# A change to a kernel

A Trainium2 kernel in raw Bass. Each change is traced through the code before it is run; then its result is given, and at the end why.

## The inputs

From the reference program:

~~~python
D_MODEL = 1024
BATCH = 1
SEQ = 128
DEPTH = 2
DEC_BATCH = 1
DEC_SEQ = 256
PAST_LEN = 128
GRID_W = 64
D_CONV = 512
CONV_K = 31
N_HEADS = 8
QK_NOPE = 64
QK_ROPE = 32
QK_DIM = QK_NOPE + QK_ROPE
V_DIM = 64
Q_LORA = 256
KV_LORA = 128
N_GROUPS = 4
EXPERTS_PER_GROUP = 4
N_EXPERTS = N_GROUPS * EXPERTS_PER_GROUP
TOP_K_IN_GROUP = 2
D_EXPERT = 256
ROPE_BASE = 10000.0
Q_BLOCK = 128
EPS = 1e-6
IN_W = 2 * D_CONV + Q_LORA + KV_LORA + QK_ROPE + 2 * D_MODEL
kernel_name = 'hybrid_conv_mla_hmoe_diffusion_step'
~~~

The reference program's inputs, by name, type and shape:

~~~text
x_prompt: float32 [1, 128, 1024]
x_sample: float32 [1, 256, 1024]
cache_ckv: float32 [1, 2, 128, 128]
cache_krope: float32 [1, 2, 128, 32]
c: float32 [1, 1024]
c_ctx: float32 [1024]
w_ada: float32 [2, 1024, 6144]
b_ada: float32 [2, 6144]
norm1: float32 [2, 1024]
w_in: float32 [2, 1024, 3488]
q_lora_norm: float32 [2, 256]
w_uq: float32 [2, 256, 768]
kv_lora_norm: float32 [2, 128]
w_ukv: float32 [2, 128, 1024]
q_norm: float32 [2, 96]
k_norm: float32 [2, 96]
w_o: float32 [2, 512, 1024]
conv_dw: float32 [2, 31, 512]
conv_dw_b: float32 [2, 512]
conv_ln_g: float32 [2, 512]
conv_ln_b: float32 [2, 512]
w_pw2: float32 [2, 512, 1024]
w_out: float32 [2, 1024, 1024]
norm2: float32 [2, 1024]
w_group: float32 [2, 1024, 4]
b_group: float32 [2, 4]
w_expert: float32 [2, 1024, 16]
b_expert: float32 [2, 16]
w1: float32 [2, 16, 1024, 256]
w3: float32 [2, 16, 1024, 256]
w2: float32 [2, 16, 256, 1024]
~~~

## The kernel

This version passes the check below. Parts that the changes do not touch are left out, as marked.

~~~python
from contextlib import ExitStack
import numpy as np
import concourse.bass as bass
from concourse import mybir
F32 = mybir.dt.float32
I32 = mybir.dt.int32
F32R = mybir.dt.float32r
ALU = mybir.AluOpType
ACT = mybir.ActivationFunctionType
AX_X = mybir.AxisListType.X
P = 128
LAYERS = 2
D = 1024
KD = D // P
CTX, LAT, PAST = 128, 256, 128
TOK = CTX + LAT
TT = TOK // P
# ... lines 18 to 30 left out
GROUPS, EPG = 4, 4
EXPERTS = GROUPS * EPG
# ... lines 33 to 37 left out
Z_W = U_W - 2 * HALF
# ... lines 39 to 41 left out
ADA_UNITS = 6 * D * KD // UNIT
ADA_FIRST = 2 * D * KD // UNIT
ADA_COLS = UNIT // KD
FIRST_STEPS = ADA_FIRST // 2
# ... lines 46 to 51 stand in the diff
def pre_stream(l):
    ada = iter([("ada", n) for n in range(ADA_FIRST, ADA_UNITS)])
    if l == 0:
        out = []
# ... lines 56 to 83 left out
PAIR = 2
# ... lines 85 to 112 left out
NR = GROUPS + EXPERTS
C_ID, C_ONE, C_TRI, C_SLOT, C_FOLD, C_ROPE, C_ORD, C_ADA = 0, 128, 256, 384, 512, 544, 544 + 64, 544 + 68
# ... lines 115 to 117 left out
QUAD = 32
QUADS = P // QUAD
# ... lines 120 to 174 left out
def pre_jobs():
    jobs = []
    def add(name, index, taker, bank=None):
        if bank is None:
            bank = add.next
            add.next = (add.next + 1) % add.banks
        jobs.append((name, index, bank, taker))
    add.next, add.banks = 1, ADA_BANK
# ... lines 183 to 216 left out
    add.next, add.banks = 0, ADA_BANK
    for c in range(KD):
        add("wo", c, "dve")
    add("srow", 0, "act")
# ... lines 221 to 230 stand in the diff
        add("hrow", c, "dve", 5 + c % 2 if c < KD - 1 else 0)
    add("rank", 0, "dve", 3)
    return jobs
JOBS = pre_jobs()
# ... lines 235 to 237 left out
TAKEN = {}
# ... lines 239 to 245 left out
def build(nc, wpre, wmoe, x0, cond, par_in, const_in, x_out, ckv_out, kr_out):
    ctx = ExitStack()
    with ctx:
# ... lines 249 to 279 left out
        rs = place("rs", Z_W, at=rs_at)
# ... lines 281 to 288 left out
        eps = place("eps", 2)
        counts = place("counts", 2 * LAYERS + 1, I32)
        rounds, before = counts[0:1, 0:LAYERS], counts[0:1, LAYERS:2 * LAYERS + 1]
# ... lines 292 to 295 left out
        XW = TOK + 2
        gates_at = region(2 * KD * TOK + 2 * KD)
        xa = v3(place("xa", KD * XW, at=gates_at + 4 * KD * TOK), KD)
        lrow = place("lrow", XW, at=gates_at)
# ... lines 300 to 366 left out
        at = [0]
# ... lines 368 to 372 left out
        lat_r = sm(6)
# ... lines 374 to 377 left out
        lg = v3(head_ss, TT)
# ... lines 379 to 396 left out
        pos = sm(TT)
# ... lines 398 to 411 left out
        ps = ctx.enter_context(nc.psum_tensor("ps", [P, 8, 512], F32))
        ident = const[:, C_ID:C_ID + P]
        ones = const[:, C_ONE:C_ONE + P]
        tri = const[:, C_TRI:C_TRI + P]
        slot_no = const[:, C_SLOT:C_SLOT + P]
        fold = const[:, C_FOLD:C_FOLD + QUAD]
# ... lines 418 to 422 left out
        route_w = pf("route_w").rearrange("p (c n) -> p c n", c=KD)
# ... lines 424 to 462 left out
        psum_full = sem("psum_full")
        taken = {"act": sem("psum_taken_by_act"), "dve": sem("psum_taken_by_dve")}
        sq_ready = sem("sq_ready")
        root_spread = sem("root_spread")
# ... lines 467 to 485 left out
        merged = sem("merged")
# ... lines 487 to 489 left out
        routed = sem("routed")
        ckv_stored = sem("ckv_stored")
        pick_ready = sem("pick_ready")
        pickT_full = sem("pickT_full")
# ... lines 494 to 525 left out
        def passes(eng, l):
            settle(eng)
            return eng.value_load(rounds[0:1, l:l + 1], min_val=1, max_val=3)
        def wait_full(eng, l, name, index=0):
            eng.wait_ge(psum_full, l * len(FULL_JOBS) + (FULL[(name, index)] + 1))
        def wait_taken(eng, l, name, index=0):
            who, n = TAKEN[(name, index)]
            eng.wait_ge(taken[who], l * N_TAKEN[who] + (n + 1))
# ... lines 534 to 539 left out
        def ps_of(name, index=0):
            return ps[:, JOBS[JOB[(name, index)]][2], :]
# ... lines 542 to 545 left out
        def make_hi(eng, l, base, use16, n):
# ... lines 547 to 551 left out
            nc.scalar.activation(w_hi[place_of(n)], slot(pre_slot(l, at)), ACT.Copy).then_inc(split_hi, 1)
# ... lines 553 to 560 left out
        def _(sp):
# ... lines 562 to 565 left out
            for l in range(LAYERS):
# ... lines 567 to 581 left out
                def experts(i, pair, layers_first=False):
                    split_base = splits_before(sp, l, i)
                    for m in range(PAIR_UNITS):
# ... lines 585 to 589 left out
                        sp.dma_start(slot(at), wmoe[l, pair, m]).then_inc(w_landed[at], 16)
# ... lines 591 to 593 left out
                sp.wait_ge(routed, l + 1)
# ... lines 595 to 608 left out
        def _(pool):
            pool.dma_start(par, par_in[0]).then_inc(par_loaded, 16)
            for l in range(LAYERS):
# ... lines 612 to 627 left out
                if l < LAYERS - 1:
                    pool.wait_ge(routed, l + 1)
                    pool.dma_start(par, par_in[l + 1]).then_inc(par_loaded, 16)
        @block.tensor
        def _(pe):
            mm = nc.tensor.matmul
# ... lines 634 to 651 left out
            def split_product(out, lhs, rhs, start=True, stop=True, await_chunk=None):
                n = len(lhs)
                for i, ((lh, ll), (rh, rl)) in enumerate(zip(lhs, rhs)):
                    if await_chunk is not None:
                        await_chunk(i)
# ... lines 657 to 680 left out
            for l in range(LAYERS):
# ... lines 682 to 684 left out
                def begin(name, index=0, source=None):
                    j = JOB[(name, index)]
                    bank = JOBS[j][2]
                    earlier = [(n, i) for n, i, b, _ in JOBS[:j] if b == bank][-1:] + ([source] if source else [])
                    last = {TAKEN[e][0]: e for e in sorted(earlier, key=lambda e: TAKEN[e][1])}
                    for e in last.values():
                        wait_taken(pe, l, *e)
                    return ps[:, bank, :]
# ... lines 693 to 722 left out
                    if n == end - 1:
                        m.then_inc(ada_full, 1)
                    held.append(raw_used)
                def square_sum():
# ... lines 727 to 742 stand in the diff
                    else:
                        wait_made(pe, base, SPLIT_AT[("lat", c // 4)])
                    n = place_of(SPLIT_AT[("lat", c // 4)])
                    a = c % 4 * LAT_W
                    w = [(w_hi[n][:, a:a + LAT_W], w_lo[n][:, a:a + LAT_W])]
                    pe.wait_ge(h_ready, l * KD + (c + 1))
                    for t in range(TT):
                        m = split_product(outs[t][:, 0:LAT_W], pairs(h_hi, h_lo, KD, t * P, (t + 1) * P)[c:c + 1],
                                          w, start=(c == 0), stop=(c == KD - 1))
                        if c == KD - 1:
                            m.then_inc(psum_full, 1)
                    if c % 4 == 3:
                        held.append(split_used)
                if l == 0:
# ... lines 757 to 761 left out
                    outs = [begin("lat", t) for t in range(TT)]
# ... lines 763 to 783 left out
                for c in range(KC):
                    w = split_unit("glu", c, KD)
                    for half, name in enumerate(("glu_a", "glu_b")):
                        out = begin(name, c)
                        split_product(out[:, 0:TOK], w(half * P, (half + 1) * P), tokens).then_inc(psum_full, 1)
# ... lines 789 to 791 left out
                    if c == LATT_AFTER:
                        for n in range(3):
                            out = begin("latT", n, source=("lat", TT - 1))
                            transposes(out, [cq[:, t, n * P:(n + 1) * P] if n < 2 else ckv[:, t, :] for t in range(TT)]
                                       ).then_inc(psum_full, 1)
# ... lines 797 to 799 left out
                for tap in range(TAPS):
                    for j in range(QUADS):
# ... lines 802 to 804 left out
                        if tap == TAPS - 1:
                            m.then_inc(psum_full, 1)
                w = raw_unit("uq", 0)
                for j in range(2 * TT):
# ... lines 809 to 811 left out
                    product(out[:, 0:n], [cqT[:, c, t * P:(t + 1) * P] for c in range(2)],
                            [w[:, c * H * QK + half * n:c * H * QK + (half + 1) * n] for c in range(2)]
                            ).then_inc(psum_full, 1)
                held.append(raw_used)
                w = raw_unit("ukv", 0)
                for t in range(KT):
                    for half, name in enumerate(("k", "v")):
                        out = begin(name, t, source=("latT", 2))
                        product(out[:, 0:512], [ckvT[:, t * P:(t + 1) * P]], [w[:, half * 512:(half + 1) * 512]]
                                ).then_inc(psum_full, 1)
                held.append(raw_used)
                out = begin("csum")
                wait_taken(pe, l, "cpart", QUADS - 1)
                for j in range(QUADS):
                    m = mm(out[QUAD * j:QUAD * (j + 1), 0:Z_W], fold, conv_parts[:, j, :], start=True, stop=True)
                m.then_inc(psum_full, 1)
                for c in range(KD):
                    w = split_unit("gate", c, KD)
                    for half in range(2):
                        out = begin("gate", 2 * c + half)
                        split_product(out[:, 0:TOK], w(half * P, (half + 1) * P), tokens).then_inc(psum_full, 1)
# ... lines 833 to 838 left out
                product(out[:, 0:Z_W], [ones] * KC, [z[:, c, :] for c in range(KC)]).then_inc(psum_full, 1)
                for n, (name, tiles) in enumerate((("qT", TT), ("kT", KT))):
                    pe.wait_ge(qk_ready, l * 2 + (n + 1))
                    for hd in range(H):
                        out = begin(name, hd)
                        transposes(out[0:QK, :], [q[:, t, hd, :] if n == 0 else k[:, t, hd, :] for t in range(tiles)]
                                   ).then_inc(psum_full, 1)
                    if n == 0:
                        out = begin("var")
                        pe.wait_ge(z_squared, l + 1)
                        product(out[:, 0:Z_W], [ones] * KC, [u[:, c, HALF:HALF + Z_W] for c in range(KC)]
                                ).then_inc(psum_full, 1)
                        ada_columns(batches_before(l, "ada") + 1)
                def scores(i):
# ... lines 853 to 856 left out
                    product(out[:, 0:n], [qT[0:QK, hd, t * P:(t + 1) * P]], [keys]).then_inc(psum_full, 1)
                def turn_probs(i):
# ... lines 859 to 865 left out
                    m.then_inc(psum_full, 1)
                def weigh(n):
# ... lines 868 to 877 left out
                    m.then_inc(psum_full if t == TT - 1 else pv_done, 1)
# ... lines 879 to 892 left out
                for c in range(4):
                    a, b = c * P, (c + 1) * P
                    split_product(ps_of("wo", c)[:, 0:TOK], [(hi[:, a:b], lo[:, a:b])], pairs(oT_hi, oT_lo, 4, 0, TOK)[3:],
                                  start=False).then_inc(psum_full, 1)
# ... lines 897 to 899 left out
                def widen(name, n, rhs, await_first=None):
                    w = split_unit(name, n, len(rhs))
                    for c in range(4):
# ... lines 903 to 905 left out
                        split_product(out[:, 0:TOK], w(c * P, (c + 1) * P), rhs).then_inc(psum_full, 1)
# ... lines 907 to 912 left out
                transposes(out, [shift_flat[:, b * P:(b + 1) * P].bitcast(F32) for b in range(2)]).then_inc(psum_full, 1)
# ... lines 914 to 916 left out
                def turn_rows(c):
                    out = begin("hrow", c)
                    pe.wait_ge(xa_ready, l * KD + (c + 1))
                    transposes(out, [xa[:, c, t * P:(t + 1) * P] for t in range(TT)]).then_inc(psum_full, 1)
                def logit_tile(c, a, stop):
                    j = c % QUADS
                    pe.wait_ge(xa_ready, l * KD + (c + 1 if a == 0 else 1))
                    n = FIELD["route_w"][0] + c * NR
                    return mm(ps_of("lrow")[QUAD * j:QUAD * (j + 1), a:XW], par[:, n:n + QUAD], xa[:, c, a:XW],
                              start=(c < QUADS), stop=stop)
                def behind_wout(c):
                    if 2 <= c < HROW_EARLY + 2:
                        turn_rows(c - 2)
                    if c == 4:
                        begin("lrow")
                        for n in range(QUADS):
                            logit_tile(n, 0, False)
                    if c == 6:
                        logit_tile(4, 0, True)
                        logit_tile(5, 0, True)
# ... lines 937 to 942 stand in the diff
                    if half == 0:
# ... lines 944 to 957 stand in the diff
                    first(mm(out[:, t:t + 1], rs[:, t * P:(t + 1) * P], ones[:, 0:1], start=(t == 0), stop=False))
                pe.wait_ge(sq_ready, l * 2 * KD + 2 * KD)
# ... lines 960 to 977 stand in the diff
                out = begin("rank")
                pe.wait_ge(onehot_ready, l + 1)
                mm(out[:, 0:(TT + 1) * GROUPS], counting[:, P:2 * P], oh_r, start=True, stop=False)
                for t in range(TT):
                    n = TT - t
                    m = mm(out[:, (t + 1) * GROUPS:(TT + 1) * GROUPS], counting[:, 0:P],
                           oh_r[:, t:t + 1, :].broadcast_to([P, n, GROUPS]), start=False, stop=(t == TT - 1))
                m.then_inc(psum_full, 1)
                assert not held
                pe.wait_ge(routed, l + 1)
                n = passes(pe, l)
# ... lines 989 to 993 left out
                def gather_weights(i):
                    n = EPG + 1
                    for b in range(PAIR):
                        m = product(ps[:, 7, FE + b * n:FE + (b + 1) * n], [pick[:, t, b * P:(b + 1) * P].bitcast(F32) for t in range(TT)],
# ... lines 998 to 1004 stand in the diff
                            first(m)
                    m.then_inc(ind_full, 1)
                def gather(i, quarter):
                    if quarter >= 2:
                        pe.wait_ge(hg_dve, i * QUARTERS + (quarter - 1))
                    for c in range(2):
                        out = ps[:, 4 + quarter % 2, c * PAIR * P:(c + 1) * PAIR * P]
                        f = 2 * quarter + c
                        for t in range(TT):
                            for part, src in enumerate((hrow_hi, hrow_lo)):
                                mm(out, src[:, t, f * P:(f + 1) * P], pick[:, t, :],
# ... lines 1016 to 1018 left out
                    for c in range(2):
                        out = ps[:, 4 + quarter % 2, c * PAIR * P:(c + 1) * PAIR * P]
                        rows = slice(QUAD * quarter, QUAD * (quarter + 1))
                        m = mm(out, srow[rows, c, :], places_sum[rows, :], start=False, stop=(c == 1))
                    m.then_inc(hg_full, 1)
                def pair_round(i, leads, last):
# ... lines 1025 to 1054 left out
                    def down(e):
# ... lines 1056 to 1058 left out
                        if e == EPG:
                            pe.wait_ge(y_dve, i * (2 * PAIR) + 2)
# ... lines 1061 to 1069 left out
                    def back(c, b):
                        if b == 1 and c in (0, KD // 2):
                            pe.wait_ge(y_dve, i * (2 * PAIR) + (2 + c // (KD // 2) + 1))
# ... lines 1073 to 1082 left out
                    for e in range(PAIR_EXPERTS):
# ... lines 1084 to 1086 left out
                        if e == 1:
                            for b in range(PAIR):
                                transposes(ps[:, 4 + b, :], [pick[:, t, b * P:(b + 1) * P].bitcast(F32) for t in range(TT)]
                                           ).then_inc(pickT_full, 1)
                        if e < PAIR_EXPERTS - 1:
                            up(e + 1, 1)
                        elif not last:
                            pe.wait_ge(pickT_taken, i * PAIR + PAIR)
# ... lines 1095 to 1102 left out
                    pe.wait_ge(pickT_taken, i * PAIR + PAIR)
# ... lines 1104 to 1107 left out
                    for c in range(BACK_EARLY, KD):
# ... lines 1109 to 1114 left out
                        if c == KD // 2:
                            pe.wait_ge(y_dve, i * (2 * PAIR) + 2 * PAIR)
# ... lines 1117 to 1119 left out
                with pe.Fori(0, n) as p:
# ... lines 1121 to 1125 left out
                    for pair in range(PAIRS):
                        pair_round(pe.snap(i0 + pair) if pair else i0, pair == 0, pair == PAIRS - 1)
        @block.scalar
        def _(act):
            af = nc.scalar.activation
            count = [0]
            def chain(ins):
                count[0] += 1
                ins.then_inc(act_order, 1)
                act.wait_ge(act_order, count[0])
            def rewind():
                if count[0]:
                    act.sem_clear(act_order)
                    count[0] = 0
            act.wait_ge(loaded, 32)
            af(cond_sb[:, :, :], cond_sb[:, :, :], ACT.Silu).then_inc(cond_ready, 1)
            act.wait_ge(set_up, 1)
            for l in range(LAYERS):
# ... lines 1144 to 1154 stand in the diff
                    for c in range(KD):
# ... lines 1156 to 1162 stand in the diff
                        if l > 0 and c == 0 or l == 0 and c % 2 == 0:
                            act.wait_ge(layer_set, c // 2 + 1 if l == 0 else FIRST_STEPS + l)
                        act.wait_ge(xn_ready, l * KD + (c + 1))
                        for st, (a, b) in enumerate(((0, CTX), (CTX, TOK))):
                            m = af(h_hi[:, c, a:b], h[:, c, a:b], ACT.Identity, bias=mod[:, c, st:st + 1], scale=1.0)
# ... lines 1168 to 1172 left out
                for t in range(TT):
                    wait_full(act, l, "lat", t)
                    src = ps_of("lat", t)
# ... lines 1176 to 1178 left out
                chain(af(unused[:, TT * LAT_W:TT * LAT_W + ROPE], pf("cache_kr"), ACT.Square, accum_out=kr_ss[:, TT:TT + 1]))
                af(lat_r[:, 0:3], lat_ss[:, 0:3], ACT.Sqrt, bias=eps[:, 0:1], scale=1.0 / QL)
                af(lat_r[:, 3:6], lat_ss[:, 3:6], ACT.Sqrt, bias=eps[:, 0:1], scale=1.0 / KVL).then_inc(lat_rms, 1)
                hi(3)
                hi(4)
                for c in range(KC):
# ... lines 1185 to 1187 left out
                    af(sig[:, c % 2, :], ps_of("glu_b", c)[:, 0:TOK], ACT.Sigmoid).then_inc(taken["act"], 1)
                    if c < KC - 1:
                        hi(5 + c)
                for j in range(QUADS):
                    wait_full(act, l, "cpart", j)
                    af(conv_parts[:, j, :], ps_of("cpart", j)[:, 0:Z_W], ACT.Copy).then_inc(taken["act"], 1)
                n_sq = 0
                for j in range(2 * TT):
# ... lines 1196 to 1203 left out
                    af(q[:, t, half * 4:half * 4 + 4, :], src.rearrange("p (h d) -> p h d", h=4), ACT.Copy
                       ).then_inc(taken["act"], 1)
                    n_sq += 1
                for t in range(KT):
# ... lines 1208 to 1211 left out
                    af(k[:, t, :, 0:NOPE], src.rearrange("p (h d) -> p h d", h=H), ACT.Copy).then_inc(taken["act"], 1)
                    n_sq += 1
                    wait_full(act, l, "v", t)
                    af(v[:, t, :], ps_of("v", t), ACT.Copy).then_inc(taken["act"], 1)
                wait_full(act, l, "csum")
                af(z[:, 0, :], ps_of("csum")[:, 0:Z_W], ACT.Identity, bias=pf("dw_b")[:, 0:1]).then_inc(taken["act"], 1)
                act.wait_ge(head_summed, l + 1)
                af(head_r[:, 0:24], head_ss[:, 0:24], ACT.Sqrt, bias=eps[:, 1:2], scale=1.0)
                af(head_r[:, 24:56], head_ss[:, 24:56], ACT.Sqrt, bias=eps[:, 0:1], scale=1.0 / QK).then_inc(head_rooted, 1)
                for c in range(2 * KD):
                    wait_full(act, l, "gate", c)
                    af(gates[:, c, :], ps_of("gate", c)[:, 0:TOK], ACT.Sigmoid).then_inc(taken["act"], 1)
                    if c % 2 and 8 + c // 2 < EARLY_SPLITS:
                        hi(8 + c // 2)
                for hd in range(H):
                    wait_full(act, l, "qT", hd)
                    af(qT[0:QK, hd, :], ps_of("qT", hd)[0:QK, 0:TOK], ACT.Copy).then_inc(taken["act"], 1)
# ... lines 1229 to 1232 left out
                af(rs[:, :], ps_of("var")[:, 0:Z_W], ACT.Sqrt, bias=eps[:, 0:1], scale=1.0 / DC).then_inc(taken["act"], 1)
                for hd in range(H):
                    wait_full(act, l, "kT", hd)
                    af(kT[0:QK, hd, :], ps_of("kT", hd)[0:QK, :], ACT.Copy).then_inc(taken["act"], 1)
                def soft(i):
# ... lines 1238 to 1242 left out
                    af(probs[i % PROBS][:, 0:n], ps_of("s", i)[:, 0:n], ACT.Exp, bias=row_max[:, i:i + 1],
                       accum_out=row_sum[:, i:i + 1]).then_inc(taken["act"], 1)
                def copy_pT(i):
# ... lines 1246 to 1249 left out
                    af(probsT[:, i % TURNED, 0:n], ps_of("pT", i)[:, 0:n], ACT.Copy).then_inc(taken["act"], 1)
                def oT_top(p):
                    wait_full(act, l, "oT", p)
                    af(oT_hi[:, p, :], ps_of("oT", p)[:, 0:TOK], ACT.Copy).then_inc(oT_hi_done, 1)
# ... lines 1254 to 1267 left out
                for c in range(KC):
                    m = af(z[:, c, :], z[:, c, :], ACT.Silu, scale=pf("ln_g")[:, c:c + 1], bias=pf("ln_b")[:, c:c + 1])
                chain(m)
                for c in range(KC):
                    af(cT_hi[:, c, 0:CTX], z[:, c, 0:CTX], ACT.Copy)
                    af(cT_hi[:, c, CTX:TOK], z[:, c, Z_LAT:Z_W], ACT.Copy).then_inc(cT_hi_done, 1)
# ... lines 1274 to 1277 left out
                af(srow, v3(ps_of("srow")[:, 0:2 * P], 2), ACT.Copy).then_inc(taken["act"], 1)
                for c in range(KD):
                    act.wait_ge(sum_raw, l * KD + (c + 1))
                    af(h_hi[:, c, :], gates[:, c, :], ACT.Copy).then_inc(sum_hi_done, 1)
# ... lines 1282 to 1284 left out
                    hi(n)
                def rows_top(c):
                    wait_full(act, l, "hrow", c)
                    af(hrow_hi[:, :, c * P:(c + 1) * P], v3(ps_of("hrow", c)[:, 0:TOK], TT), ACT.Copy).then_inc(hrow_hi_done, 1)
# ... lines 1289 to 1302 stand in the diff
                    rows_top(c)
                act.wait_ge(routed, l + 1)
                n = passes(act, l)
                rewind()
                settle(act)
                def gathered(i, quarter):
                    act.wait_ge(hg_full, i * QUARTERS + (quarter + 1))
                    af(hg_hi[:, 2 * quarter:2 * quarter + 2, :], v3(ps[:, 4 + quarter % 2, :], 2), ACT.Copy
                       ).then_inc(hg_hi_done, 1)
                def sums_placed(i):
                    act.wait_ge(ind_full, i + 1)
                    af(places_sum, ps[:, 3, 0:PAIR * P], ACT.Copy).then_inc(ind_taken, 1)
                def make_hi_of(i):
                    mbase = act.snap(splits_before(act, l, i) + PRE_SPLITS)
                    m16 = act.snap(landed16(act, i))
                    def hi(m):
                        act.wait_ge(w_landed[moe_slot(l, m)], m16 + turns_in(l, PRE_UNITS[l] + m))
                        act.wait_ge(split_used, mbase + (m - MOE_PLACES + 1))
                        af(w_hi[m % MOE_PLACES], slot(moe_slot(l, m)), ACT.Copy).then_inc(split_hi, 1)
                    return hi
                def pair_round(i, last):
# ... lines 1324 to 1326 left out
                    def places(_):
                        for b in range(PAIR):
                            act.wait_ge(pickT_full, i * PAIR + (b + 1))
                            af(pickT[b], ps[:, 4 + b, 0:TOK], ACT.Copy).then_inc(pickT_taken, 1)
# ... lines 1331 to 1337 left out
                    def hT(e):
# ... lines 1339 to 1341 left out
                        af(hT_hi[:, e % 2, :, :], v3(ps[:, 6 + e % 2, 0:FE], 2), ACT.Copy).then_inc(hT_hi_done, 1)
                    def total(n):
                        b, half = divmod(n, 2)
                        act.wait_ge(w2_done, ex0 + (b + 1) * EPG)
                        af(y_hi[b][:, half * 512:(half + 1) * 512], ps[:, half, :], ACT.Copy).then_inc(y_hi_done, 1)
# ... lines 1347 to 1369 left out
        def _(dve):
            vt = nc.vector.tensor_tensor
            vs = nc.vector.tensor_scalar
# ... lines 1373 to 1379 left out
            def chain(ins):
                mark(ins)
                dve.wait_ge(dve_order, count[0])
            def rewind():
                dve.wait_ge(dve_order, count[0])
                dve.sem_clear(dve_order)
                count[0] = 0
# ... lines 1387 to 1404 left out
            def first_finish(b):
# ... lines 1406 to 1408 left out
                bias = const[:, C_ADA:C_ADA + 2 * ADA_FIRST].rearrange("p (k b c) -> p b c k", k=2, c=2)[:, b]
                vt(out, src, bias.unsqueeze(3).broadcast_to([P, 2, 2, 2]), ALU.add).then_inc(adaT_taken, 1)
            dve.sem_inc(split_lo, 1)
            dve.sem_inc(x_moe, KD)
            for l in range(LAYERS):
                done = rounds_before(dve, l)
                base = splits_before(dve, l, done)
                def add_squares(c):
                    dve.wait_ge(sq_ready, l * 2 * KD + (KD + c + 1))
                    m = vt(rs[:, 0:TOK], h[:, 0, :] if c == 1 else rs[:, 0:TOK], h[:, c, :], ALU.add)
                    if c == KD - 2:
                        m.then_inc(sums_ready, 1)
                    else:
                        chain(m)
                dve.wait_ge(par_loaded, l * 16 + 16)
                def gain(which, name, a=0, b=KD):
                    return stt(amp[:, which, a:b, :], mod[:, 24 * which + 8 + a:24 * which + 8 + b, :], 1.0,
                               pf(name)[:, a:b].unsqueeze(2).broadcast_to([P, b - a, 2]), ALU.add, ALU.mult)
# ... lines 1427 to 1434 left out
                def lat_part(a, b):
                    dve.wait_ge(split_hi, base + 1)
                    return lower(w_lo[place_of(0)][:, a:b], slot(pre_slot(l, PRE_AT[l][SPLIT[0]]))[:, a:b],
# ... lines 1438 to 1447 stand in the diff
                else:
                    dve.wait_ge(adaT_taken, batches_before(l, "ada"))
                    gain(0, "norm1").then_inc(layer_set, 1)
                    root()
                    lat_part(0, 2 * LAT_W).then_inc(lat_begun, 1)
                def norm(below):
                    wait_full(dve, l, "spread")
                    for c in range(KD):
                        for st, (a, b) in enumerate(((0, CTX), (CTX, TOK))):
                            m = stt(h[:, c, a:b], x[:, c, a:b], amp[:, 0, c, st:st + 1], ps_of("spread")[:, a:b],
# ... lines 1458 to 1475 left out
                def below(c):
                    dve.wait_ge(h_hi_done, l * KD + (c + 1))
                    for st, (a, b) in enumerate(((0, CTX), (CTX, TOK))):
                        m = stt(h_lo[:, c, a:b], h[:, c, a:b], mod[:, c, st:st + 1],
                                h_hi[:, c, a:b].bitcast(F32), ALU.add, ALU.subtract)
                        if c == KD - 1 and st == 0:
                            m.then_inc(taken["dve"], 1)
# ... lines 1483 to 1489 left out
                for t in range(TT):
# ... lines 1491 to 1493 left out
                    copy(kr[:, t, :], src[:, QL + KVL:QL + KVL + ROPE]).then_inc(taken["dve"], 1)
# ... lines 1495 to 1518 left out
                for c in range(KC):
# ... lines 1520 to 1523 left out
                    vt(u[:, c, U_LAT:U_LAT + LAT], src[:, CTX:TOK], sig[:, c % 2, CTX:TOK], ALU.mult
                       ).then_inc(taken["dve"], 1)
                    if c == LATT_AFTER:
                        mark(copy(ckvT[:, TOK:KEYS], pf("cache_ckv")))
                        for n in range(3):
# ... lines 1529 to 1531 left out
                            vs(dst, ps_of("latT", n)[:, 0:TOK], part, None, ALU.mult).then_inc(taken["dve"], 1)
# ... lines 1533 to 1567 left out
                vt(hs4, hs4, kr_ss.unsqueeze(2).broadcast_to([P, KT, H]), ALU.add).then_inc(head_summed, 1)
# ... lines 1569 to 1604 left out
                m.then_inc(taken["dve"], 1)
# ... lines 1606 to 1620 left out
                def copy_pT(i):
# ... lines 1622 to 1625 left out
                    copy(probsT[:, i % TURNED, 0:n], ps_of("pT", i)[:, 0:n]).then_inc(taken["dve"], 1)
                def invert(i):
                    wait_taken(dve, l, "s", i)
                    nc.vector.reciprocal(row_sum[:, i:i + 1], row_sum[:, i:i + 1]).then_inc(sums_inverted, 1)
                def oT_rest(p):
                    dve.wait_ge(oT_hi_done, l * 4 + (p + 1))
                    lower(oT_lo[:, p, :], ps_of("oT", p)[:, 0:TOK], oT_hi[:, p, :]).then_inc(taken["dve"], 1)
# ... lines 1633 to 1667 left out
                for c in range(KD):
                    wait_full(dve, l, "wo", c)
                    vt(gates[:, KD + c, :], gates[:, KD + c, :], ps_of("wo", c)[:, 0:TOK], ALU.mult
                       ).then_inc(taken["dve"], 1)
                    if c % 4 == 3:
                        lo(next(splits))
                def finish_sum(c):
                    dve.wait_ge(sum_hi_done, l * KD + (c + 1))
                    lower(h_lo[:, c, :], gates[:, c, :], h_hi[:, c, :]).then_inc(merged, 1)
                for c in range(KD):
                    wait_full(dve, l, "pw2", c)
                    vt(gates[:, c, :], gates[:, c, :], ps_of("pw2", c)[:, 0:TOK], ALU.mult).then_inc(taken["dve"], 1)
# ... lines 1680 to 1687 left out
                def rows_rest(c):
                    dve.wait_ge(hrow_hi_done, l * KD + (c + 1))
                    lower(hrow_lo[:, :, c * P:(c + 1) * P], v3(ps_of("hrow", c)[:, 0:TOK], TT),
                          hrow_hi[:, :, c * P:(c + 1) * P]).then_inc(taken["dve"], 1)
                dve.wait_ge(gain2_ready, l + 1)
                mark(copy(xa[:, :, TOK:XW], shift2))
                for c in range(KD):
# ... lines 1695 to 1707 left out
                    m.then_inc(taken["dve"], 1)
# ... lines 1709 to 1717 left out
                wait_taken(dve, l, "ss", 1)
# ... lines 1719 to 1736 left out
                wait_full(dve, l, "lg")
                src = ps_of("lg")[:, 0:(TT + 2) * NR].rearrange("p (t n) -> p t n", n=NR)
                chain(vt(lshift, src[:, TT:TT + 2, :], pf("route_b").unsqueeze(1).broadcast_to([P, 2, NR]), ALU.add))
                for t in range(TT):
                    m = stt(lg[:, t, :], src[:, t, :], inv[:, t:t + 1], lshift[:, min(t, 1), :], ALU.mult, ALU.add)
                m.then_inc(taken["dve"], 1)
                wait_taken(dve, l, "lg")
                g_lg = lg[:, :, 0:GROUPS]
                chain(nc.vector.tensor_reduce(best, g_lg, AX_X, ALU.max))
# ... lines 1746 to 1750 left out
                rank = ps_of("rank")[:, 0:(TT + 1) * 4].rearrange("p (t n) -> p t n", n=4)
                mark(vt(tie, rank[:, 0:TT, :], oh_g, ALU.mult))
                nc.vector.tensor_reduce(most[:, 0:1], rank[:, TT, :], AX_X, ALU.max).then_inc(taken["dve"], 1)
                dve.wait_ge(dve_order, count[0])
                mark(nc.vector.tensor_reduce(pos, tie, AX_X, ALU.add))
                wait_taken(dve, l, "rank")
                chain(vs(most[:, 1:2], most[:, 0:1], float(P), 1.0, ALU.is_gt, ALU.add))
                chain(stt(most[:, 2:3], most[:, 0:1], float(2 * P), most[:, 1:2], ALU.is_gt, ALU.add))
# ... lines 1759 to 1773 stand in the diff
                        own = tmp16[:, t * 16:(t + 1) * 16].rearrange("p (e g) -> p e g", e=EPG)
                        mark(vt(own, lg[:, t, GROUPS:NR].rearrange("p (g e) -> p e g", g=GROUPS),
                                oh_g[:, t, :].unsqueeze(1).broadcast_to([P, EPG, GROUPS]), ALU.mult))
                    dve.wait_ge(dve_order, count[0])
                    chain(nc.vector.tensor_reduce(e_own.rearrange("p t e -> p (t e)"),
                                                  tmp16.rearrange("p (n g) -> p n g", g=GROUPS), AX_X, ALU.add))
                    chain(nc.vector.tensor_reduce(m1, e_own, AX_X, ALU.max))
                    chain(one_hot(oh_1, e_own, m1))
                    chain(stt(e_rest, oh_1, -3.0e38, e_own, ALU.mult, ALU.add))
                    chain(nc.vector.tensor_reduce(m2, e_rest, AX_X, ALU.max))
                    vt(ex[:, :, 4], m2, m1, ALU.subtract).then_inc(ex_in, PAIRS)
                def weigh_experts(i0):
                    chain(one_hot(oh_2, e_rest, m2))
                    dve.wait_ge(ex_out, dve.snap(i0 + PAIRS))
                    mark(nc.vector.tensor_reduce(gw, exo[:, :, 0:4], AX_X, ALU.add))
                    chain(vs(dn, exo[:, :, 4], 1.0, None, ALU.add))
                    chain(vt(dn, dn, gw, ALU.mult))
                    chain(nc.vector.reciprocal(v1, dn))
                    chain(vt(v1, v1, inv, ALU.mult))
                    chain(vt(v2, v1, exo[:, :, 4], ALU.mult))
# ... lines 1794 to 1796 left out
                def weighed(i):
                    dve.wait_ge(cwg_full, i + 1)
                    copy(cwg, ps[:, 7, FE:FE + PAIR * (EPG + 1)].rearrange("p (b n) -> p b n", b=PAIR)).then_inc(cwg_taken, 1)
# ... lines 1800 to 1809 left out
                def pair_round(i, pair, last):
# ... lines 1811 to 1819 left out
                        stt(hm[:, e % 2, :], hs[:, e % 2, :], cwg[:, e // EPG, e % EPG:e % EPG + 1], ps[:, 2 + e % 2, FE:2 * FE],
                            ALU.mult, ALU.mult).then_inc(hm_ready, 1)
                    def hT(e):
                        dve.wait_ge(hT_hi_done, ex0 + (e + 1))
# ... lines 1824 to 1832 stand in the diff
                        lo512, hi512 = half * 512, (half + 1) * 512
                        lower(y_lo[b][:, lo512:hi512], ps[:, half, :], y_hi[b][:, lo512:hi512]).then_inc(y_dve, 1)
                    for kind, n in pair_steps(last):
# ... lines 1836 to 1841 left out
                    for c, bank in enumerate(BACK_BANKS):
                        dve.wait_ge(back_full, i * KD + (c + 1))
                        for st, (a, b) in enumerate(((0, CTX), (CTX, TOK))):
                            m = stt(x[:, c, a:b], ps[:, bank, a:b], mod[:, 40 + c, st:st + 1], x[:, c, a:b],
                                    ALU.mult, ALU.add)
                        m.then_inc(x_moe, 1)
# ... lines 1848 to 1854 stand in the diff
                    gathered(i0, 1)
                    choose(i0)
                    lo(1)
                    gathered(i0, 2)
                    gathered(i0, 3)
                    weigh_experts(i0)
                    lo(2)
# ... lines 1862 to 1869 stand in the diff
def _unit(a):
    out = np.zeros((P, UNIT), np.float32)
    out[:, :a.shape[1]] = a
# ... lines 1873 to 1893 left out
def _params(w, l):
    row = lambda a: np.broadcast_to(a.reshape(1, -1), (P, a.size))
# ... lines 1896 to 1943 left out
~~~

## The check

Each version is built for the chip and then run in the instruction-level simulator with its race detector on. The run must end, and the outputs must be finite and agree with the reference within bounds. A version can fail by a data race, a semaphore race, a deadlock, NaN or inf, wrong values, a read of memory that it has not written, or a refusal by the build. The simulator fills memory that was never written with NaN and refuses most reads of bytes that still belong to an earlier tile.

## Change 1, to the kernel above

~~~diff
--- before.py
+++ after.py
@@ -46,6 +46,7 @@
 GATE_ADAS = [(1, 2, 2, 2, 2, 2, 1, 1), (1,) * KD]
 ADA_AHEAD = 3
 ADA_BANK = 7
+QTOK = TOK // 4
 COND_AT = 32 - 2
 LAT_ADA = 3
 NEXT_WOUT = (1, 1, 2, 0)
@@ -221,10 +222,11 @@
     for c in range(KD):
         add("pw2", c, "dve")
     for c in range(KD):
+        if c == KD - 1:
+            add("lrow", 0, "act", 2)
         add("wout", c, "dve", c % 2)
         if 2 <= c < HROW_EARLY + 2:
             add("hrow", c - 2, "dve", 5 + c % 2)
-    add("lrow", 0, "act", 2)
     add("ss", 1, "act", 3)
     add("lg", 0, "dve", 4)
     for c in range(HROW_EARLY, KD):
@@ -727,16 +729,19 @@
                     out = begin("ss", 0)
                     for c in range(KD):
                         pe.wait_ge(sq_ready, l * 2 * KD + (c + 1))
-                        for t in range(TT):
-                            m = mm(out[:, t:t + 1], h[:, c, t * P:(t + 1) * P], ones[:, 0:1],
-                                   start=(c + t == 0), stop=(c == KD - 1 and t == TT - 1))
-                            if c + t == 0:
+                        for j in range(QUADS):
+                            m = mm(out[QUAD * j:QUAD * (j + 1), 0:QTOK], ones[:, 0:QUAD],
+                                   h[:, c, j * QTOK:(j + 1) * QTOK], start=(c == 0), stop=(c == KD - 1))
+                            if c + j == 0:
                                 first(m)
                     m.then_inc(psum_full, 1)
                 def spread_root():
                     out = begin("spread")
                     pe.wait_ge(root_spread, l + 1)
-                    mm(out[:, 0:TOK], ones, rs[:, 0:TOK], start=True, stop=True).then_inc(psum_full, 1)
+                    for j in range(QUADS):
+                        row = slice(QUAD * j, QUAD * j + 1)
+                        m = mm(out[:, j * QTOK:(j + 1) * QTOK], ones[row, :], rs[row, 0:QTOK], start=(j == 0), stop=(j == QUADS - 1))
+                    m.then_inc(psum_full, 1)
                 def latent(c, outs):
                     if l > 0 and c < 2:
                         pe.wait_ge(lat_begun, l)
@@ -937,6 +942,21 @@
                         logit_tile(7, TOK, True)
                         if l < LAYERS - 1:
                             ada_columns(batches_before(l, "next") + 1)
+                def sum_merged(i):
+                    pe.wait_ge(merged, l * KD + (i + 1))
+                def last_row(i):
+                    if i == KD - 1:
+                        logit_tile(6, 0, True).then_inc(psum_full, 1)
+                def fold_rows():
+                    out = begin("lg")
+                    wait_taken(pe, l, "lrow")
+                    for t in range(TT):
+                        mm(out[:, t * NR:(t + 1) * NR], lrow[:, t * P:(t + 1) * P], fold[:, 0:NR],
+                           start=(t == 0), stop=False)
+                    for st in range(2):
+                        n = (TT + st) * NR
+                        mm(out[:, n:n + NR], lrow[:, TOK + st:TOK + st + 1].broadcast_to([P, P]), fold[:, 0:NR],
+                           start=False, stop=False)
                 tokens = pairs(h_hi, h_lo, KD, 0, TOK)
                 for c in range(KD):
                     n, half = divmod(c, 2)
@@ -944,14 +964,13 @@
                         w = split_unit("wout", n, KD)
                     out = begin("wout", c)
                     split_product(out[:, 0:TOK], w(half * P, (half + 1) * P), tokens,
-                                  await_chunk=(lambda i: pe.wait_ge(merged, l * KD + (i + 1))) if c == 0 else None
-                                  ).then_inc(psum_full, 1)
+                                  await_chunk={0: sum_merged, KD - 1: last_row}.get(c)).then_inc(psum_full, 1)
                     if half == 1:
                         held.append(split_used)
                         for e in adas_after(l, "wout", n):
                             ada(e)
                     behind_wout(c)
-                logit_tile(6, 0, True).then_inc(psum_full, 1)
+                fold_rows()
                 out = begin("ss", 1)
                 pe.wait_ge(sums_ready, l + 1)
                 for t in range(TT):
@@ -960,18 +979,11 @@
                 for t in range(TT):
                     m = mm(out[:, t:t + 1], h[:, KD - 1, t * P:(t + 1) * P], ones[:, 0:1], start=False, stop=(t == TT - 1))
                 m.then_inc(psum_full, 1)
-                out = begin("lg")
+                out = ps_of("lg")
                 pe.wait_ge(xa_ready, l * KD + KD)
                 for t in range(TT):
-                    mm(out[:, t * NR:(t + 1) * NR], xa[:, KD - 1, t * P:(t + 1) * P], route_w[:, KD - 1, :],
-                       start=(t == 0), stop=False)
-                wait_taken(pe, l, "lrow")
-                for t in range(TT):
-                    mm(out[:, t * NR:(t + 1) * NR], lrow[:, t * P:(t + 1) * P], fold[:, 0:NR], start=False, stop=False)
-                for st in range(2):
-                    n = (TT + st) * NR
-                    m = mm(out[:, n:n + NR], lrow[:, TOK + st:TOK + st + 1].broadcast_to([P, P]), fold[:, 0:NR],
-                           start=False, stop=(st == 1))
+                    m = mm(out[:, t * NR:(t + 1) * NR], xa[:, KD - 1, t * P:(t + 1) * P], route_w[:, KD - 1, :],
+                           start=False, stop=(t == TT - 1))
                 m.then_inc(psum_full, 1)
                 for c in range(HROW_EARLY, KD):
                     turn_rows(c)
@@ -998,7 +1010,7 @@
                                     [cwr[:, t, :] for t in range(TT)])
                     m.then_inc(cwg_full, 1)
                 def place_sums(i):
-                    pe.wait_ge(pick_ready, i * PAIR + PAIR)
+                    pe.wait_ge(pick_ready, i * PAIR + (l + 1) * PAIR)
                     for t in range(TT):
                         m = mm(ps[:, 3, 0:PAIR * P], rms_rows[:, t, :], pick[:, t, :], start=(t == 0), stop=(t == TT - 1))
                         if t == 0:
@@ -1144,11 +1156,11 @@
                 done = rounds_before(act, l)
                 base = splits_before(act, l, done)
                 base16 = landed16(act, done)
+                af(lat_r[:, 0:1], eps[:, 0:1], ACT.Sqrt)
                 act.wait_ge(x_loaded, 16)
                 def hi(n):
                     make_hi(act, l, base, base16, n)
                 def norm():
-                    af(lat_r[:, 0:1], eps[:, 0:1], ACT.Sqrt)
                     if l > 0:
                         act.wait_ge(split_used, base)
                         hi(0)
@@ -1156,7 +1168,7 @@
                         act.wait_ge(x_moe, done * KD + (c + 1))
                         af(h[:, c, :], x[:, c, :], ACT.Square).then_inc(sq_ready, 1)
                     wait_full(act, l, "ss", 0)
-                    af(lat_r[:, 0:TT], ps_of("ss", 0)[:, 0:TT], ACT.Sqrt, bias=eps[:, 0:1],
+                    af(rs[:, 0:QTOK], ps_of("ss", 0)[:, 0:QTOK], ACT.Sqrt, bias=eps[:, 0:1],
                        scale=1.0 / D).then_inc(taken["act"], 1)
                     hi(1 if l > 0 else 0)
                     for c in range(KD):
@@ -1289,14 +1301,15 @@
                 for c in range(KD):
                     if 3 <= c < HROW_EARLY + 3:
                         rows_top(c - 3)
+                    if c == KD - 1:
+                        wait_full(act, l, "lrow")
+                        af(lrow, ps_of("lrow")[:, 0:XW], ACT.Copy).then_inc(taken["act"], 1)
                     wait_taken(act, l, "wout", c)
                     if c == KD - 1:
                         af(rms[:, 0:1], eps[:, 0:1], ACT.Sqrt)
                     af(h[:, c, :], x[:, c, :], ACT.Square).then_inc(sq_ready, 1)
                     if c == KD - 2:
                         af(counting, const[:, C_ONE:C_ONE + 2 * P], ACT.Copy)
-                wait_full(act, l, "lrow")
-                af(lrow, ps_of("lrow")[:, 0:XW], ACT.Copy).then_inc(taken["act"], 1)
                 wait_full(act, l, "ss", 1)
                 af(rms, ps_of("ss", 1)[:, 0:TT], ACT.Sqrt, bias=eps[:, 0:1], scale=1.0 / D).then_inc(taken["act"], 1)
                 for c in range(HROW_EARLY, KD):
@@ -1438,10 +1451,7 @@
                                  w_hi[place_of(0)][:, a:b])
                 def root():
                     wait_taken(dve, l, "ss", 0)
-                    chain(nc.vector.reciprocal(lat_r[:, 0:TT], lat_r[:, 0:TT]))
-                    for t in range(TT):
-                        m = vs(rs[:, t * P:(t + 1) * P], ident, lat_r[:, t:t + 1], None, ALU.mult)
-                    m.then_inc(root_spread, 1)
+                    nc.vector.reciprocal(rs[:, 0:QTOK], rs[:, 0:QTOK]).then_inc(root_spread, 1)
                 if l == 0:
                     root()
                     first_gain(0)
@@ -1759,15 +1769,16 @@
                 mark(copy(rounds[0:1, l:l + 1], most[0:1, 2:3]))
                 chain(stt(low[0:1, 0:1], most[0:1, 2:3], float(PAIRS), prev[0:1, :], ALU.mult, ALU.add))
                 copy(before[0:1, l + 1:l + 2], low[0:1, 0:1]).then_inc(routed, 1)
-                dve.wait_ge(routed, l + 1)
-                n = passes(dve, l)
-                rewind()
                 def make_pick(g):
                     for b in range(PAIR):
                         for t in range(TT):
                             m = vs(pick[:, t, b * P:(b + 1) * P], slot_no, pos[:, t:t + 1], oh_g[:, t, g + b:g + b + 1],
                                    ALU.is_equal, ALU.mult)
                         m.then_inc(pick_ready, 1)
+                make_pick(0)
+                dve.wait_ge(routed, l + 1)
+                n = passes(dve, l)
+                rewind()
                 def choose(i0):
                     mark(vt(ex[:, :, 0:4], g_lg, b4(best), ALU.subtract))
                     for t in range(TT):
@@ -1824,9 +1835,12 @@
                         lower(hT_lo[e % 2], v3(ps[:, 6 + e % 2, 0:FE], 2), hT_hi[:, e % 2, :, :]
                               ).then_inc(hT_taken, 1)
                     def places(_):
-                        if not last:
-                            dve.wait_ge(pickT_full, i * PAIR + PAIR)
-                            make_pick((pair + 1) * PAIR)
+                        dve.wait_ge(pickT_full, i * PAIR + PAIR)
+                        if last:
+                            chain(vs(pos, pos, -float(P), None, ALU.add))
+                        make_pick(0 if last else (pair + 1) * PAIR)
+                        if last:
+                            rewind()
                     def total(n):
                         b, half = divmod(n, 2)
                         dve.wait_ge(y_hi_done, i * (2 * PAIR) + (n + 1))
@@ -1848,7 +1862,6 @@
                     dve.wait_ge(x_moe, i * KD + 2 * KD)
                 with dve.Fori(0, n) as p:
                     i0 = dve.snap(done + p * PAIRS)
-                    make_pick(0)
                     lo = make_lo_of(i0)
                     lo(0)
                     gathered(i0, 0)
@@ -1862,8 +1875,6 @@
                     weighed(i0)
                     for pair in range(PAIRS):
                         pair_round(dve.snap(i0 + pair) if pair else i0, pair, pair == PAIRS - 1)
-                    chain(vs(pos, pos, -float(P), None, ALU.add))
-                    rewind()
 def _fold(w, cols):
     kk, n = w.shape
     return w.reshape(kk // P, P, n // cols, cols).transpose(2, 1, 0, 3).reshape(n // cols, P, kk // P * cols)
~~~

### Trace

1. The diff, in order.
 - `QTOK = TOK // 4` is 384/4 = 96.
 - `lrow` (bank 2, taker ACT) moves in the job list to just before `wout` 7.
 - `square_sum` now writes four partition quadrants of the `ss` 0 bank, 96 columns each.
 - `spread_root` becomes four one-row products into the `spread` bank.
 - New PE helpers are `sum_merged`, `last_row` and `fold_rows`; the `lg` products are split around `ss` 1.
 - `place_sums` waits for `pick_ready` at a layer-dependent value.
 - ACT: the dummy Sqrt moves to the head of the layer, the root goes to `rs[:, 0:QTOK]`, and the `lrow` copy comes before square 7.
 - DVE: `root` is one reciprocal, `make_pick(0)` leaves the loop head, and the `pos` step and `rewind` move into `places`.

2. `lrow` order. In the list the sequence is `wout` 6, its `hrow` (if early), `lrow`, `wout` 7. PE issues `behind_wout(6)`, then the products of `wout` 7. Before chunk 7, `last_row(7)` issues `logit_tile(6, 0, True).then_inc(psum_full, 1)`, and `wout` 7 counts after it. The increments match the list. Bank 2's predecessor is the same, since the jobs passed over use banks 0, 1, 5 and 6. On the ACT list `lrow` still lies between `srow` and `ss` 1, so the `taken["act"]` numbers hold.

3. Could `last_row` stall PE for good? `logit_tile(6, 0)` waits for `xa_ready` at l*8+7, which DVE raises from `wout` 6; that job is already full and independent of `wout` 7. `fold_rows` then waits for ACT's `lrow` copy. At c = 7 ACT does `rows_top(4)` at most, whose turn PE issued at c = 6, then waits for `lrow`, already signalled. No cycle closes here.

4. `lrow` sits at `gates_at`, over `gates[:, 0]` and two values of `gates[:, 1]`. Could the earlier copy overwrite a sum still needed? Every `finish_sum` raises `merged`, and PE passed `merged` at l*8+8 during `wout` 0, before `lrow` became full. ACT's write follows all those reads.

5. `lg` in two parts. `fold_rows` does `begin("lg")`, starts bank 4 with t = 0 only, and writes three blocks plus the two shift blocks without clearing again. `ss` 1 lies in bank 3. The last three products use `start=False` and add `xa[:, 7]` to the token blocks. The first clear covers the bank, so each block is overwritten once and then added to. `psum_full` for `lg` comes after that of `ss` 1, as listed.

6. Picks and counts, PAIR = 2. Layer 0: the early `make_pick(0)` gives 2, and `place_sums(0)` wants 0+2. Every pair round adds 2, the last included, so round i wants 2i+2. After N rounds of layer 0 the count is 2N+2; layer 1's `make_pick(0)` brings 2N+4, and round i = N wants 2N+2*2. The numbers agree on a middle trip as well.

7. Does the last round's pick overwrite something PE still reads? DVE first waits `pickT_full` at i*PAIR+PAIR, PE's transposes at e = 1, which follow the gather and the place sums in PE order. `chain` on `pos` waits before `make_pick(0)` reads it. The early pick reads `pos` and `oh_g`; the `pos` reduction was marked and the later `chain(vs(most...` waits for its count. Ordered.

8. `rewind()` now sits inside `places`. Steps after it must not raise `dve_order`, or the next trip would start above 0. The printed `total`, `hT`, `hm` and `x` updates raise other semaphores. The order in `pair_steps` and some DVE lines are left out, so nothing further follows from that.

9. `square_sum`: `ones[:, 0:QUAD]` stationary, 128 contraction rows, output at partition 32j, 96 columns. These are four column tiles using all rows, on disjoint quadrants, each with `start=(c == 0)`. For c = 0, 4 and 7 the sums accumulate per quadrant; all 128 partitions are written before ACT reads 96 columns. ACT's `taken` precedes DVE's reciprocal, and `root_spread` precedes PE. The early dummy Sqrt reads `eps` after `set_up`.

10. `spread_root`: for j = 0..3, `ones[row, :]` and `rs[row, 0:QTOK]` start at partitions 0, 32, 64 and 96. Each operand start is legal, with K = 1, so the four products occupy row groups 0, 1, 2 and 3. Each writes `out[:, j * QTOK:(j + 1) * QTOK]`: all 128 partitions, columns 0:96, 96:192, 192:288, 288:384 of the same bank. Only j = 0 clears the bits, so the intended values would be right: token j*96+k receives the root held in quadrant j.

11. Do the four writes have an order? Between them stands no wait; the sole semaphore is raised after j = 3. They differ in row group, and the Trainium skill's TensorE page says such matmuls run concurrently, about 4 ns apart at their starts, with 96 columns each streaming for much longer. Its PSUM page says different row tiles may not access one bank at the same time, that software must synchronise them, and that two such writes to one bank × quadrant raise the collision error at 4 or more fp32 columns per matmul, with silently wrong sums at 1-2. Disjoint columns do not separate them: the rule goes by bank and quadrant. In-order completion on PE gives an order of ends, not exclusion during the writes.

12. Does any line close it? The old code was one matmul with all 128 rows (`ones`, `rs[:, 0:TOK]`), so it had no second row tile. In `gather` both `srow[rows, c, :]` products of one quarter share a row group, and the quarters sharing a bank are separated by `hg_dve`. The four `cpart` results are read from `ps_of("cpart", j)` separately and folded afterwards. Nothing printed separates the four spreads.

13. Weighing. Counts, job order, overlays and the pick handover close. The spread's four row tiles in one bank are unsynchronised in both layers, at the start of each. Forecast: a PSUM bank conflict among TensorE writes, met in layer 0 first. The doubt is whether the check models concurrency between row tiles; if it takes PE as serial, the values come out right.

Verdict before the run: it fails with a data race (chance of passing: 42 in 100).

### Result

The version failed with a data race.

~~~text
PsumBankConflict: PSUM bank conflict (core 0): PE WRITE(ps) and the earlier PE WRITE(ps) both use PSUM bank 2, partitions 0-31, and nothing orders them: the earlier instruction is PE instruction #41 and engine PE is only synchronized with PE instructions through #32. PSUM collision: two Tensor Engine matmuls from different row tiles (stationary operands at SBUF partitions 0 and 32, tiling mode 32x128) write the same PSUM bank quadrant (partitions 0-127 and 0-127) without ordering. The PE array runs different row tiles of one tiling mode concurrently; on trn2 this is NRT error 1004 (PSUM_COLLISION) at 4 or more fp32 columns per matmul and silently wrong sums at 1-2 columns.
Prior Instruction I-1330 :  PE Matmult wait:S[root_spread]>=1 out=[dt.float32@ps_set+1024:[[4096, 128], [1, 96]]] in=[dt.float32@rs_59_set:[[399, 1], [1, 96]], dt.float32@const_52_set+128:[[628, 1], [1, 128]]] start_tensor_calc=True stop_tensor_calc=False tile_size=(32, 128) tile_position=(0, 0) 
Current Instruction I-1331 :  PE Matmult out=[dt.float32@ps_set+1120:[[4096, 128], [1, 96]]] in=[dt.float32@rs_59_set+12768:[[399, 1], [1, 96]], dt.float32@const_52_set+20224:[[628, 1], [1, 128]]] start_tensor_calc=False stop_tensor_calc=False tile_size=(32, 128) tile_position=(32, 0) 
~~~

## Trying a fix

Step 11 found it: prior I-1330, tile position (0, 0), and current I-1331, tile position (32, 0), are the j = 0 and j = 1 products of `spread_root`, unordered in bank 2. A repair must use one row tile: all 128 rows, with one column of `ident` selecting row 32j.

~~~diff
--- before.py
+++ after.py
@@ -740,6 +740,6 @@
                     pe.wait_ge(root_spread, l + 1)
                     for j in range(QUADS):
-                        row = slice(QUAD * j, QUAD * j + 1)
-                        m = mm(out[:, j * QTOK:(j + 1) * QTOK], ones[row, :], rs[row, 0:QTOK], start=(j == 0), stop=(j == QUADS - 1))
+                        pick_row = ident[:, QUAD * j:QUAD * j + 1].broadcast_to([P, P])
+                        m = mm(out[:, j * QTOK:(j + 1) * QTOK], pick_row, rs[:, 0:QTOK], start=(j == 0), stop=(j == QUADS - 1))
                     m.then_inc(psum_full, 1)
                 def latent(c, outs):
~~~

All four products now use every row, so queue order suffices as in the other full-height groups. Each adds one root and 127 zero terms; `rs[:, 0:QTOK]` is finite on all partitions. The `lg` shift products already use a broadcast stationary operand. The remaining risk is a fault hidden later, chiefly a left-out DVE step that raises `dve_order` after the moved `rewind()`, or an overlay reached sooner by `rs` or `lrow`. The printed counts agree, so passing is likely. Chance of passing: 83 in 100.

The patched version passed the check.

The pass confirms that no two row tiles meet in the spread's bank. It also shows that the moved `rewind()` and the `lrow` copy meet no fault in this check, though no run tested a hunk alone. The patched version was not run on a chip. It cures the fault and keeps the rest of change 1. "A repair must use one row tile" is too strong: waits between the products would also order them.

## Why change 1 failed

The deciding rule is on the Trainium skill's PSUM page: two TensorE writes from different row tiles of one tiling mode may not be in one bank × quadrant together, and software has to keep them apart. At 96 columns, above the limit of 4, a run on the chip would raise error 1004 too. Before the change, `ones` with `rs[:, 0:TOK]` was one full-height product, so no second row tile existed.

The trace in hindsight. Steps 10 and 11 decided it, and they hold. Step 2 lists too many banks: `lrow` passes over only `wout` 7 in bank 1 and, if early, `hrow` 5 in bank 6; neither is bank 2, so its point stands. Step 5 says that each block of `lg` is overwritten once and then added to; that is true of the three token blocks only, since the two shift blocks are written once and nothing is added to them. The doubt in step 13, whether the check models concurrent row tiles, is settled: it does. The failing run stopped at the first pair in layer 0 and did not reach layer 1. Step 12's remark on `cpart` rested partly on left-out lines, step 8 left the order in `pair_steps` open, and step 4 took the place of `gates` without a printed line. The patched version keeps the `lrow` move, the pick counts and the moved `rewind()`, so the check accepts them together.

To carry over. When matmuls run from different row tiles of one tiling mode, as when a full-height matmul is cut into products whose operands start at partitions 0, 32, 64 and 96, check whether their outputs share a PSUM bank and quadrant with no wait for the earlier one's completion between them; disjoint columns do not separate row tiles.
